# Modulated hybrid layer: convolution branch, sparse attention and squared-ReLU feed-forward

A Trainium2 kernel in Tile, and a series of changes to it. Each change is traced through the code, then its result is given.

The kernel runs one layer over 512 tokens of width 2048: normed and modulated projections, a gated convolution branch, sparse attention with compressed keys, and a feed-forward block. Weights stream from HBM by DMA and are split on ScalarE and VectorE into a high and a low float32r part, and `mm3` accumulates three TensorE matmuls per product in PSUM. Most tensors live in the 29 rotating slots of `mainp`, while `stage`, `attc`, `side`, `pa` and `ffp` are open for only part of the kernel. `Order` records every call with its operands' tile names and column ranges, plans an issue order and emits it. The framework then turns the reads and writes of each tile into semaphore waits, and frees a slot once all accesses to its tile are done.

## The inputs

The reference program's inputs, by name, type and shape:

~~~text
x: float32 [1, 512, 2048]
c: float32 [1, 2048]
w_ada: float32 [1, 2048, 12288]
b_ada: float32 [1, 12288]
norm1_g: float32 [1, 2048]
w_in: float32 [1, 2048, 5656]
conv_w: float32 [1, 3, 1024]
conv_b: float32 [1, 1024]
cmp_pe_k: float32 [1, 32, 128]
cmp_pe_v: float32 [1, 32, 128]
cmp_w1_k: float32 [1, 4096, 256]
cmp_w2_k: float32 [1, 256, 128]
cmp_w1_v: float32 [1, 4096, 256]
cmp_w2_v: float32 [1, 256, 128]
gnorm_conv_g: float32 [1, 1024]
gnorm_attn_g: float32 [1, 1024]
w_out: float32 [1, 2048, 2048]
norm2_g: float32 [1, 2048]
w_ff1: float32 [1, 2048, 8192]
w_ff2: float32 [1, 8192, 2048]
normf_g: float32 [2048]
~~~

## The kernel

This version passes the check below. Parts that the changes do not touch are left out, as marked.

~~~python
import math
from itertools import cycle
from contextlib import ExitStack
import concourse.bass as bass
import concourse.tile as tile
from concourse import mybir
from concourse._compat import with_exitstack
F32 = mybir.dt.float32
F32R = mybir.dt.float32r
BF16 = mybir.dt.bfloat16
AF = mybir.ActivationFunctionType
OP = mybir.AluOpType
AX = mybir.AxisListType
P = 128
T = 512
D = 2048
NK = D // P
HD = 128
NG = 2
NR = 4
NQ = T // P
NCMP = (T - 32) // 16 + 1
EPS = 1e-6
NEG = -1e30
SCALE = HD ** -0.5
BLOB = 1072
SLOT = 1032
NMAIN = 29
NSIDE = 7
NWA = 8
NBANK = 6
SLACK = 4.0
FAST = 395e3
V_BADA, V_N1, V_CW, V_CB, V_GC, V_GA, V_N2, V_NF, V_C, V_ID, V_END = \
    0, 96, 112, 136, 144, 152, 160, 176, 192, 208, 336
C_COS, C_SIN, C_MASK, C_CMASK, C_ROW, C_END = 0, 512, 1024, 1152, 1280, 1281
M_SH1, M_SC1, M_G1, M_SH2, M_SC2, M_G2 = range(6)
class Order:
    RATE = 340e3
    class Node:
        __slots__ = ("i", "eng", "call", "cost", "lag", "size", "preds", "succs", "late", "loose", "born",
                     "begin", "ready", "left", "lane", "slack", "table", "due")
    def __init__(self, tc, tag, count, passes=1):
        self.tc, self.tag, self.count, self.passes = tc, tag, count, passes
        self.lane, self.kept, self.slack, self.table = 0, set(), 0.0, 0
        self.due, self.waits = None, False
        self.nodes, self.past, self.seen, self.rings = [], {}, {}, {}
        self.outer, self.loose = set(), False
        for e in ("tensor", "vector", "scalar", "sync", "gpsimd"):
            setattr(self, e, Order.Engine(self, e, getattr(tc.nc, e)))
    class Engine:
        def __init__(self, order, name, real):
            self.order, self.name, self.real = order, name, real
        def __getattr__(self, op):
            def record(*args, **kw):
                self.order.record(self.name, op, getattr(self.real, op), args, kw)
            return record
    @staticmethod
    def extent(ap):
        pat = list(ap.ap)
        if ap.space == bass.MemoryType.DRAM:
            return ap.name, ap.offset, ap.offset + sum((n - 1) * abs(s) for s, n in pat)
        if ap.space == bass.MemoryType.PSUM:
            return ap.name, 0, T
        lo = ap.offset % pat[0][0] if pat[0][0] else ap.offset
        return ap.name, lo, lo + sum((n - 1) * abs(s) for s, n in pat[1:])
    @staticmethod
    def width(ap):
        n = 1
        for _, c in list(ap.ap)[1:]:
            n *= c
        return n
# ... lines 73 to 142 left out
    def keep(self, tile):
        self.kept.add(tile.name)
    def emit(self):
# ... lines 146 to 164 left out
        for _, i in sorted(best[1]):
            ins = self.tc.keep_in_program_order(nodes[i].call())
            if nodes[i].born:
                if prev is not None:
                    self.tc.add_manual_dep(
# ... lines 170 to 173 left out
    def plan(self, ideal, t, fixed):
# ... lines 175 to 203 left out
        while len(out) < len(nodes):
            best = None
            for e in free:
# ... lines 207 to 211 left out
                for x, k, q in c:
                    at = max(free[e], x.ready + x.slack, wire - 2.0 if x.size else 0.0)
                    if x.born:
                        last = max(rank[n] for n in x.born)
                        if last >= len(given):
                            continue
                        at = max(at, given[last])
                    if x.table and x.table != table:
                        at = max(at, free[e] + 1.28)
# ... lines 221 to 259 left out
def hybrid_layer(ctx: ExitStack, tc: tile.TileContext, a, out):
    nc = tc.nc
    PSUM = bass.MemoryType.PSUM
    consts = ctx.enter_context(tc.tile_pool(name="consts", bufs=1))
    small = ctx.enter_context(tc.tile_pool(name="small", bufs=4))
    mainp = ctx.enter_context(tc.tile_pool(name="mainp", bufs=NMAIN))
    dram = ctx.enter_context(tc.tile_pool(name="dram", bufs=1, space=bass.MemoryType.DRAM))
    front = ExitStack()
    attc = front.enter_context(tc.tile_pool(name="attc", bufs=1))
    stage = front.enter_context(tc.tile_pool(name="stage", bufs=2))
    def slot(dtype=F32, name="m"):
        return mainp.tile([P, SLOT], dtype, name=name, tag="m")
    def pair(dtype=F32, name="m"):
        return slot(dtype, name)[:, :2 * T].rearrange("p (a b) -> p a b", a=2)
    xs = [pair(name="x2") for _ in range(NK // 2)]
    nc = order = Order(tc, xs[0].tensor.tag, NMAIN, passes=6)
    order.waits = True
    ts = [small.tile([P, T], F32, name="t", tag="t", bufs=5) for _ in range(5)]
    scr, temps = ts[0].bitcast(BF16), cycle(ts[1:])
    accums = cycle([small.tile([P, T], F32, name="sacc", tag="acc2k", bufs=2) for _ in range(2)])
    wraw = cycle([stage.tile([P, BLOB], F32, name="raw", bufs=3) for _ in range(3)])
    whl = cycle([[stage.tile([P, BLOB], F32R, name=n) for n in ("wh", "wl")] for _ in range(2)])
    accs = cycle([small.tile([P, 2], F32, name="acc") for _ in range(4)])
    def temp(shape=(P, T), dtype=F32, name=None):
        t = next(temps)[:, :math.prod(shape[1:])].bitcast(dtype)
        if len(shape) == 4:
            return t.rearrange("p (a b c) -> p a b c", b=shape[2], c=shape[3])
        return t if len(shape) == 2 else t.rearrange("p (a b) -> p a b", b=shape[2])
    def accum(name=None):
        return next(accums)
    class lane:
        def __init__(self, n):
            self.n = n
        def __enter__(self):
            self.n, order.lane = order.lane, self.n
        def __exit__(self, *_):
            order.lane = self.n
    class floating:
        def __enter__(self):
            order.loose = True
        def __exit__(self, *_):
            order.loose = False
    def weights(src, cols=1024, spare=False):
        raw = next(wraw)[:, :cols]
        nc.sync.dma_start(out=raw, in_=src)
        wh, wl = (slot(F32R, name="sw") for _ in range(2)) if spare else next(whl)
        wh, wl = wh[:, :cols], wl[:, :cols]
        nc.scalar.activation(wh, raw, AF.Copy)
        nc.vector.tensor_tensor(out=wl, in0=raw, in1=wh.bitcast(F32), op=OP.subtract)
        return wh, wl
    def split(dst, src):
        nc.scalar.activation(dst[:, 0], src, AF.Copy)
        nc.vector.tensor_tensor(out=dst[:, 1], in0=src, in1=dst[:, 0].bitcast(F32), op=OP.subtract)
    def mm3(ps, lh, ll, rh, rl, start, stop, more=False):
        nc.tensor.matmul(ps, lh, rh, start=start, stop=False, skip_group_check=more)
        nc.tensor.matmul(ps, lh, rl, start=False, stop=False, skip_group_check=more)
        nc.tensor.matmul(ps, ll, rh, start=False, stop=stop, skip_group_check=more)
    vec = consts.tile([P, V_END], F32, name="vec")
    order.due = 0.0
    nc.sync.dma_start(out=vec, in_=a["vec"][:, :V_END])
    order.due = None
    ident = vec[:, V_ID:V_END]
    for i in range(NK // 2):
        nc.sync.dma_start(out=xs[i], in_=a["xt"][i])
    cst = attc.tile([P, C_END - C_MASK], F32, name="cst")
    cmask = cst[:, C_CMASK - C_MASK:C_ROW - C_MASK].rearrange("p (b n) -> p b n", b=NQ)
    rowv = cst[:, C_ROW - C_MASK:]
    mask = cst[:, :C_CMASK - C_MASK]
    rot = pair(name="rot")
    cos, sin = rot[:, 0], rot[:, 1]
    ones = consts.tile([P, P], F32, name="ones")
    nc.vector.memset(ones, 1.0)
    eps = consts.tile([P, 1], F32, name="eps")
    nc.vector.memset(eps, EPS)
    mod = consts.tile([P, 96], F32, name="mod")
    aff = consts.tile([P, 2 * NK], F32, name="aff")
    cs = [pair(name="cs") for _ in range(2)]
    sc = small.tile([P, NK], F32, name="sc")
    nc.scalar.activation(sc, vec[:, V_C:V_ID], AF.Tanh, scale=0.5)
    nc.vector.tensor_scalar(sc, sc, 1.0, 0.5, op0=OP.add, op1=OP.mult)
    nc.vector.tensor_tensor(out=sc, in0=sc, in1=vec[:, V_C:V_ID], op=OP.mult)
    order.due = 0.0
    nc.scalar.activation(small.tile([P, 1], F32, name="junk"), eps, AF.Sqrt)
    order.due = None
    part_done = set()
    ring = [slot(name="wa")[:, :1024] for _ in range(NWA)]
    turn = [0]
    def dot(w, i, acc):
        nc.vector.scalar_tensor_tensor(out=scr, in0=w, scalar=1.0, in1=cs[i].rearrange("p a b -> p (a b)"),
                                       op0=OP.mult, op1=OP.mult, accum_out=acc[:, i:i + 1])
    def bias_in(n, acc):
        nc.vector.scalar_tensor_tensor(out=mod[:, n:n + 1], in0=acc[:, 0:1], scalar=acc[:, 1:2],
                                           in1=vec[:, V_BADA + n:V_BADA + n + 1], op0=OP.add, op1=OP.add)
# ... lines 353 to 364 left out
    def col(which, k):
        return mod[:, which * NK + k:which * NK + k + 1]
    def row_norm(bank, square, width, dst, t0=0, t1=NQ):
        total = bank()
        for t in range(t0, t1):
            nc.tensor.matmul(total[:, t:t + 1], square[:, t * P:(t + 1) * P], ones[:, 0:1],
                             start=True, stop=True)
        return row_bcast(bank, total[:, t0:t1], width, dst[:, t0 * P:t1 * P])
    def row_bcast(bank, total, width, dst):
        n = total.shape[-1]
        rs = small.tile([P, NQ], F32, name="rs")[:, :n]
        nc.scalar.activation(rs, total, AF.Sqrt, scale=1.0 / width, bias=eps)
        nc.vector.reciprocal(rs, rs)
        ps = spread(bank, rs)
        if dst is not None:
            nc.scalar.activation(dst, ps[:, :n * P], AF.Copy)
        return ps
    def diagonal(v):
        n = v.shape[-1]
        dg = temp([P, NQ, P], name="dg")[:, :n]
        nc.vector.tensor_tensor(out=dg, in0=ident[:, None, :].to_broadcast([P, n, P]),
                                    in1=v[:, :, None].to_broadcast([P, n, P]), op=OP.mult)
        return dg
    def spread(bank, v):
        n = v.shape[-1]
        dg = diagonal(v)
        ps = bank()
        nc.tensor.matmul(ps[:, :n * P], ones, dg.rearrange("p a b -> p (a b)"), start=True, stop=True)
        return ps
    def modulate(x, k, which, sh):
        t = temp(name="tmod")[:, :x.shape[-1]]
        nc.scalar.activation(t, x, AF.Identity, scale=aff[:, which * NK + k:which * NK + k + 1],
                                 bias=col(sh, k))
        return t
    def scale_col(which, k, sc, g):
        nc.vector.scalar_tensor_tensor(out=aff[:, which * NK + k:which * NK + k + 1], in0=col(sc, k),
                                           scalar=1.0, in1=vec[:, g + k:g + k + 1], op0=OP.add, op1=OP.mult)
    proj = ExitStack()
    side = proj.enter_context(tc.tile_pool(name="side", bufs=NSIDE, reuse_waits="tile"))
    psp = proj.enter_context(tc.tile_pool(name="psp", bufs=8, space=PSUM))
    banks = cycle([psp.tile([P, T], F32, name="ps") for _ in range(8)])
    def bank():
        return next(banks)
    spreads = [spread(bank, sc[:, 4 * i:4 * i + 4]) for i in range(4)]
    total = bank()
    for i in range(NK // 2 - 1):
# ... lines 411 to 430 left out
    def tokens(k, r):
        x = xs[k // 2][:, k % 2]
        if k < 3:
            nc.vector.scalar_tensor_tensor(out=x, in0=r, scalar=aff[:, k:k + 1], in1=x, op0=OP.mult, op1=OP.mult)
            h = side.tile([P, 2, T], F32R, name="h")
# ... lines 436 to 438 left out
        h = side.tile([P, 2, T], F32R, name="h") if k < NSIDE else pair(F32R, name="h_m")
# ... lines 440 to 442 left out
    def low(h, t, sh=None):
        if sh is None:
            nc.vector.tensor_tensor(out=h[:, 1], in0=t, in1=h[:, 0].bitcast(F32), op=OP.subtract)
        else:
            nc.vector.scalar_tensor_tensor(out=h[:, 1], in0=t, scalar=sh, in1=h[:, 0].bitcast(F32), op0=OP.add,
                                               op1=OP.subtract)
        hs.append(h)
    def rope(dst, ps):
        t = pair(name="rt")
        nc.vector.tensor_tensor(out=t[:, 0], in0=ps, in1=cos, op=OP.mult)
        yield 0.65
        nc.vector.tensor_tensor(out=t[0:64, 1], in0=ps[64:128], in1=sin[64:128], op=OP.mult)
        yield 0.65
        nc.vector.tensor_tensor(out=t[64:128, 1], in0=ps[0:64], in1=sin[0:64], op=OP.mult)
        yield 0.65
        nc.vector.tensor_tensor(out=dst, in0=t[:, 0], in1=t[:, 1], op=OP.add)
        yield 0.65
    def rope_split(dst, ps, scale):
        t = temp(name="rs2")
        yield from rope(t, ps)
        nc.scalar.activation(dst[:, 0], t, AF.Copy, scale=scale)
        yield 0.0
        nc.vector.scalar_tensor_tensor(out=dst[:, 1], in0=t, scalar=scale, in1=dst[:, 0].bitcast(F32),
                                           op0=OP.mult, op1=OP.subtract)
        yield 0.65
    kc, kwin = [], []
    kslc = [attc.tile([P, 2, 32 + T], F32R, name=f"kslc{g}") for g in range(NG)]
# ... lines 470 to 501 left out
    def blob(s):
        return weights(a[steps[s][0]][steps[s][1]])
# ... lines 504 to 519 left out
    nc.scalar.activation(small.tile([P, 1], F32, name="junk"), eps, AF.Tanh)
# ... lines 521 to 528 left out
    for s, (name, k) in enumerate(steps[:-1]):
# ... lines 530 to 536 left out
        if s < 3:
            for ww, j in ((wh, 0), (wl, 0), (wh, 1)):
                for n, c in enumerate(cols):
                    nc.tensor.matmul(ps[n], ww[:, c], hs[k][:, j], start=first and ww is wh and j == 0,
                                     stop=last and j == 1)
        else:
            for n, c in enumerate(cols):
                mm3(ps[n], wh[:, c], wl[:, c], hs[k][:, 0], hs[k][:, 1], first, last)
        ready = max(ready, clock) if s < 3 else ready
        ready += 5.6
        if s + 1 < len(steps):
# ... lines 548 to 553 left out
            if s < 3:
                w = blob(s + 1)
                clock += 1.2
        if last:
            for n in range(8):
                if k < 8:
                    if n % 2 == 0:
                        pp = pair(name="part")
                    part[grp, n] = pp[:, n % 2]
                    nc.scalar.activation(part[grp, n], ps[n], AF.Copy)
                else:
                    nc.vector.tensor_tensor(out=part[grp, n], in0=ps[n], in1=part[grp, n], op=OP.add)
# ... lines 566 to 583 left out
    both = [next(banks) for _ in range(8)]
    banks, others = cycle(both[:NBANK]), cycle(both[NBANK:])
    def other():
        return next(others)
# ... lines 588 to 601 left out
    def tick():
        if background:
            try:
                with lane(-1):
                    next(background[0])
            except StopIteration:
                background.pop(0)
    def project(src, tiles):
        ps = bank()
        for half in range(2):
            wh, wl = ahead.pop() if ahead else weights(src(half))
            for j in range(8):
                k = half * 8 + j
                s = slice(j * P, (j + 1) * P)
                mm3(ps, wh[:, s], wl[:, s], tiles[k][:, 0], tiles[k][:, 1], k == 0, k == NK - 1)
            tick()
            more_ada(1)
        return ps
    vcmp = attc.tile([P, NG, 2, P], F32R, name="vcmp")
    cw2 = pair(name="cw2").rearrange("p a b -> p (a b)")[:, :576]
    nc.sync.dma_start(out=cw2, in_=a["vec"][:, V_END:])
    def compress(which, src):
        pe = cw2[:, which * 32:which * 32 + 32]
        w2 = [cw2[:, 64 + (which * 2 + i) * P:64 + (which * 2 + i + 1) * P] for i in range(2)]
        parts = []
        for hf in range(2):
            t = slot(name="ct")
            nc.vector.memset(t[:, 1024:SLOT], 0.0)
            tv = t[:, :1024].rearrange("p (l g n) -> p l g n", g=NG, n=32)
            n = 32 - hf
            for g in range(NG):
                nc.vector.tensor_tensor(
                    out=tv[:, :, g, :n],
                    in0=src[g].rearrange("p (n l) -> p l n", l=16)[:, :, hf:],
                    in1=pe[:, hf * 16:hf * 16 + 16, None].to_broadcast([P, 16, n]), op=OP.add)
            if hf:
                nc.vector.memset(tv[:, :, :, 31:], 0.0)
            hi = slot(F32R, name="chi")
            lo = slot(F32R, name="clo")
            nc.scalar.activation(hi, t, AF.Copy)
            nc.vector.tensor_tensor(out=lo, in0=t, in1=hi.bitcast(F32), op=OP.subtract)
            parts.append((hi, lo))
            if hf:
                w = weights(a["cmp_w1"][which * 8], spare=True)
            yield
        pc = other()
        for blk in range(8):
            wh, wl = w
            hi, lo = parts[blk // 4]
            for j in range(4):
                l = blk * 4 + j
                s = slice(j * 256, (j + 1) * 256)
                m = slice((l % 16) * 64, (l % 16) * 64 + 66)
                mm3(pc[:66, :256], hi[:, m], lo[:, m], wh[:, s], wl[:, s], l == 0, l == 31)
            if blk < 7:
                w = weights(a["cmp_w1"][which * 8 + blk + 1], spare=True)
            yield
        hid = temp([P, 256], name="hid")[:64]
        tt = temp([P, 256], name="htt")[:64]
        nc.scalar.activation(hid, pc[:64, :256], AF.Copy)
        nc.vector.tensor_tensor(out=tt, in0=hid, in1=hid, op=OP.mult)
        nc.vector.tensor_scalar(tt, tt, 0.044715, 1.0, op0=OP.mult, op1=OP.add)
        nc.vector.tensor_tensor(out=tt, in0=tt, in1=hid, op=OP.mult)
        nc.scalar.activation(tt, tt, AF.Tanh, scale=math.sqrt(2.0 / math.pi))
        nc.vector.tensor_scalar(tt, tt, 1.0, 0.5, op0=OP.add, op1=OP.mult)
        nc.vector.tensor_tensor(out=hid, in0=hid, in1=tt, op=OP.mult)
# ... lines 668 to 670 left out
        hidt = temp([P, 2, NG, 32], name="hidt")
        nc.scalar.activation(hidt.rearrange("p i g n -> p (i g n)"), pt[:, :P], AF.Copy)
        yield
        if which == 0:
# ... lines 675 to 692 left out
    for j in range(8):
# ... lines 694 to 706 left out
        if 3 * j >= 8:
            nc.scalar.activation(z, got[0], AF.Copy)
            got[0] = z
        nc.vector.tensor_tensor(out=v, in0=got[1], in1=got[0], op=OP.mult)
# ... lines 711 to 725 left out
    gates = attc.tile([P, NQ, NG, NR, 3], F32, name="gates")
    vv = {}
    for g in range(NG):
        pv = [bank() for _ in range(NQ)]
        for blk in range(4):
            wh, wl = weights(a["w_v"][g * 4 + blk], BLOB)
            more_ada(1)
            for j in range(4):
                k = blk * 4 + j
                s = slice(j * 268, (j + 1) * 268)
                for t in range(NQ):
                    c = slice(t * P, (t + 1) * P)
                    mm3(pv[t][:, :268], hs[k][:, 0, c], hs[k][:, 1, c], wh[:, s], wl[:, s],
                        k == 0, k == NK - 1)
            if g == 0 and blk == 1:
                with floating():
                    row_norm(other, sacc, 1024, rc)
                    nc.scalar.activation(small.tile([P, 1], F32, name="junk"), rc[:, 0:1], AF.Tanh)
# ... lines 744 to 755 left out
    def head(n):
        q = pair(F32R, name="q")
        for _ in rope_split(q, raws[n], SCALE):
            pass
        qs.append(q)
    def mixed(j):
        y = ys[j // 2][:, j % 2]
        nc.vector.scalar_tensor_tensor(out=y, in0=y, scalar=vec[:, V_GC + j:V_GC + j + 1], in1=rc,
                                       op0=OP.mult, op1=OP.mult)
        m = pair(F32R, name="mix")
        split(m, y)
        mix.append(m)
    def between():
        for n in range(NR):
            head(n)
            yield
        for j in range(8):
            mixed(j)
            if j % 2:
                yield
# ... lines 776 to 804 left out
    pa = att.enter_context(tc.tile_pool(name="pa", bufs=8, reuse_waits="tile"))
    pss = att.enter_context(tc.tile_pool(name="pss", bufs=3, space=PSUM, reuse_waits="tile"))
    psv = att.enter_context(tc.tile_pool(name="psv", bufs=1, space=PSUM, reuse_waits="tile"))
    psw = att.enter_context(tc.tile_pool(name="psw", bufs=2, space=PSUM, reuse_waits="tile"))
    pst = att.enter_context(tc.tile_pool(name="pst", bufs=2, space=PSUM, reuse_waits="tile"))
    ssq = attc.tile([P, NG, NQ], F32, name="ssq")
# ... lines 811 to 816 left out
    pws = cycle([psw.tile([P, T], F32, name="pw") for _ in range(2)])
    scores = cycle([pss.tile([P, T], F32, name="s") for _ in range(3)])
    turned = cycle([pst.tile([P, T], F32, name="pt") for _ in range(2)])
    pvs = cycle([psv.tile([P, T], F32, name="pv")])
    ps_ = cycle([pa.tile([P, T], F32, name="p") for _ in range(8)])
    tts = cycle([pa.tile([P, 2, T], F32R, name="tt", bufs=3) for _ in range(3)])
    pcs = cycle([attc.tile([P, NR + 3, 32], F32, name="pc", bufs=2) for _ in range(2)])
    srs = cycle([attc.tile([P, P], F32, name="sr")])
    cols4 = {n: cycle([small.tile([P, NR], F32, name=n) for _ in range(4)]) for n in ("nm", "sm", "cf", "rs")}
    def out_conv(m):
        if m % 2 == 0:
            x1.append(pair(name="x1"))
            order.keep(x1[-1])
            nc.sync.dma_start(out=x1[-1], in_=a["xt"][m // 2])
        ps = next(pws)
        wh, wl = oc[m] if m < 2 else weights(a["w_oc"][m])
        with lane(2):
            for k in range(8):
                s = slice(k * P, (k + 1) * P)
                mm3(ps, wh[:, s], wl[:, s], mix[k][:, 0], mix[k][:, 1], k == 0, k == 7)
        x = x1[m // 2][:, m % 2]
        nc.vector.scalar_tensor_tensor(out=x, in0=ps, scalar=col(M_G1, m), in1=x, op0=OP.mult, op1=OP.add)
    def attention(g, qb):
        L = (qb + 1) * P
# ... lines 841 to 846 left out
        for b in (1, 2):
# ... lines 848 to 852 left out
            for r in range(NR):
# ... lines 854 to 865 left out
                if o:
                    nc.vector.tensor_tensor(out=pc[:, r], in0=s[:, :o], in1=cm, op=OP.add)
                probs[b, r] = p
            nc.vector.reciprocal(cf, sm)
# ... lines 870 to 873 left out
        if L == T:
            s = next(scores)
            with lane(1):
                for r in range(NR):
                    q = qs[g * NR + r]
                    mm3(s[:, r * 32:r * 32 + 32], q[:, 0, qc], q[:, 1, qc], kslc[g][:, 0, :32],
                        kslc[g][:, 1, :32], True, True)
            nc.vector.tensor_tensor(out=pc, in0=s[:, :P].rearrange("p (r n) -> p r n", r=NR),
                                    in1=cm[:, None, :].to_broadcast([P, NR, 32]), op=OP.add)
        nm, sm, cf = (next(cols4[n]) for n in ("nm", "sm", "cf"))
        nc.vector.tensor_reduce(out=nm, in_=pc, axis=AX.X, op=OP.max, negate=True)
        nc.vector.tensor_tensor(out=pc, in0=pc, in1=nm[:, :, None].to_broadcast([P, NR, 32]), op=OP.add)
        nc.scalar.activation(pc, pc, AF.Exp)
        nc.vector.tensor_reduce(out=sm, in_=pc, axis=AX.X, op=OP.add)
        nc.vector.reciprocal(cf, sm)
        if qb == 0:
            nc.vector.scalar_tensor_tensor(out=cf, in0=cf, scalar=rowv, in1=gates[:, qb, g, :, 0],
                                           op0=OP.mult, op1=OP.mult)
        else:
            nc.vector.tensor_tensor(out=cf, in0=cf, in1=gates[:, qb, g, :, 0], op=OP.mult)
        nc.vector.tensor_tensor(out=pc, in0=pc, in1=cf[:, :, None].to_broadcast([P, NR, 32]), op=OP.mult)
        pv = next(pvs)
        for b in (1, 2):
            for kb in range(qb + 1):
# ... lines 898 to 902 left out
                v = vv[g, kb][:, :, (b - 1) * P:b * P]
                mm3(pv, v[:, 0], v[:, 1], tt[:, 0], tt[:, 1], b == 1 and kb == 0, b == 2 and kb == qb)
            if b == 1:
                pt = next(turned)
# ... lines 907 to 910 left out
                split(tt, pt)
                mm3(pv, vcmp[:, g, 0], vcmp[:, g, 1], tt[:, 0], tt[:, 1], False, False)
        sq = temp(name="sq")
        nc.scalar.activation(sq, pv, AF.Square)
        for r in range(NR):
            nc.scalar.activation(ya[g * NR + r][:, qc], pv[:, r * P:(r + 1) * P], AF.Copy)
        sr = next(srs)
        nc.vector.tensor_reduce(out=sr, in_=sq.rearrange("p (r t) -> p t r", r=NR), axis=AX.X, op=OP.add)
# ... lines 919 to 925 left out
    for g in range(NG):
        for r in range(NR):
            if r % 2 == 0:
                y2 = pair(name="ya")
            ya.append(y2[:, r % 2])
        for qb in range(NQ):
            attention(g, qb)
            if g == 0:
                head(NR + qb)
            for _ in range(1 + (g and qb < 3)):
                out_conv(m)
                m += 1
    tot = small.tile([P, NQ], F32, name="tot")
    nc.vector.tensor_tensor(out=tot, in0=ssq[:, 0], in1=ssq[:, 1], op=OP.add)
    ra = accum("rc")
    row_bcast(lambda: next(turned), tot, 1024, ra)
    mixa = []
    for j in range(8):
        y = ya[j]
        nc.vector.scalar_tensor_tensor(out=y, in0=y, scalar=vec[:, V_GA + j:V_GA + j + 1], in1=ra,
                                       op0=OP.mult, op1=OP.mult)
        mt = pair(F32R, name="mixa")
        order.keep(mt)
        split(mt, y)
        mixa.append(mt)
# ... lines 951 to 958 left out
    order.waits = True
    order.table = 2
    ffn = ExitStack()
    ffp = ffn.enter_context(tc.tile_pool(name="ffp", bufs=2, reuse_waits="tile"))
    psf = ffn.enter_context(tc.tile_pool(name="psf", bufs=8, space=PSUM, reuse_waits="tile"))
    HT = T // 2
    rw = cycle([ffp.tile([P, 1024], F32, name="rw", bufs=6) for _ in range(6)])
    gt = cycle([ffp.tile([P, 2, 2, HT], F32R, name="gt", bufs=3) for _ in range(3)])
    gb = cycle([ffp.tile([P, 2, HT], F32R, name="gb", bufs=1)])
    p1s = cycle([ffp.tile([P, HT], F32, name="p1", bufs=3) for _ in range(3)])
    sg = {t: cycle([ffp.tile([P, 1024], d, name="sg", bufs=2) for _ in range(2)])
          for t, d in (("first", F32R), ("sums", F32), ("last", F32R))}
    hl = cycle([ffp.tile([P, 2, 1024], F32R, name="hl", bufs=3) for _ in range(3)])
    banks = cycle([psf.tile([P, T], F32, name="pf") for _ in range(8)])
    LO, HI = slice(0, HT), slice(HT, T)
    halves = (LO, HI)
    whole = slice(0, T)
    def bankf():
        return next(banks)
    def raw_blob(src):
        raw = next(rw)
        nc.sync.dma_start(out=raw, in_=src)
        return raw
    def hl_tile():
        t = next(hl)
        return t[:, 0], t[:, 1]
    def hilo(dst, src, minus=False):
        if minus:
            nc.scalar.activation(dst[0], src, AF.Copy, scale=-1.0)
            nc.vector.scalar_tensor_tensor(out=dst[1], in0=src, scalar=-1.0, in1=dst[0].bitcast(F32),
                                           op0=OP.mult, op1=OP.subtract)
        else:
            nc.scalar.activation(dst[0], src, AF.Copy)
            nc.vector.tensor_tensor(out=dst[1], in0=src, in1=dst[0].bitcast(F32), op=OP.subtract)
        return dst
    def square_into(sacc, xm, c, first):
        if first:
            nc.scalar.activation(sacc[:, c], xm, AF.Square)
        else:
            sq = temp(name="sq")[:, c]
            nc.scalar.activation(sq, xm, AF.Square)
            nc.vector.tensor_tensor(out=sacc[:, c], in0=sacc[:, c], in1=sq, op=OP.add)
    def residual(ps, m, c):
        xm = x1[m // 2][:, m % 2, c]
        nc.vector.scalar_tensor_tensor(out=xm, in0=ps, scalar=col(M_G1, m), in1=xm,
                                       op0=OP.mult, op1=OP.add)
        square_into(sacc, xm, c, m == 0)
    x1d = [dram.tile([P, 2, T], F32, name=f"x1d{i}") for i in range(NK // 2)]
    sacc = accum()
    pm = [bankf() for _ in range(8)]
    for k in range(8):
        wh, wl = oa[k] if k < 2 else hilo(hl_tile(), raw_blob(a["w_oa"][k]))
        for i in range(8):
            s = slice(i * P, (i + 1) * P)
            mm3(pm[i], wh[:, s], wl[:, s], mixa[k][:, 0], mixa[k][:, 1], k == 0, k == 7)
    for i in range(8):
        residual(pm[i][:, whole], i, whole)
# ... lines 1016 to 1018 left out
    for i in range(8):
# ... lines 1020 to 1028 left out
        kept.append(hilo(dst, raw_blob(a["w_oa2"][i])))
    def late_out(hf):
        ps = []
        for i in range(8):
            if i % 2 == 0:
                ps.append(bankf())
            wh, wl = kept[i]
            for k in range(8):
                s = slice(k * P, (k + 1) * P)
                mm3(ps[-1][:, halves[i % 2]], wh[:, s], wl[:, s], mixa[k][:, 0, halves[hf]],
                    mixa[k][:, 1, halves[hf]], k == 0, k == 7)
        for i in range(8):
            c = halves[hf]
            residual(ps[i // 2][:, halves[i % 2]], 8 + i, c)
            if i % 2:
# ... lines 1044 to 1048 left out
    def tslot():
        return slot(F32R, name="tk")[:, :4 * HT].rearrange("p (k h t) -> p k h t", k=2, h=2)
    def tsplit(dst, src):
        nc.scalar.activation(dst[:, :, 0], src, AF.Copy)
        nc.vector.tensor_tensor(out=dst[:, :, 1], in0=src, in1=dst[:, :, 0].bitcast(F32), op=OP.subtract)
    def sub(dst, x, y, op=OP.subtract):
        nc.vector.tensor_tensor(out=dst, in0=x, in1=y, op=op)
    def normed(kp, hf):
        c = halves[hf]
        x = x1[kp]
        t = temp((P, 2, HT), name="xr")
        nc.vector.tensor_tensor(out=t, in0=x[:, :, c], in1=r2[:, None, c].to_broadcast([P, 2, HT]),
                                op=OP.mult)
        for u in range(2):
            k = 2 * kp + u
            nc.scalar.activation(x[:, u, c], t[:, u], AF.Identity, scale=aff[:, NK + k:NK + k + 1],
                                 bias=col(M_SH2, k))
    def half_norm(hf, dst):
        with floating():
            row_norm(bankf, sacc, D, dst, 2 * hf, 2 * hf + 2)
    def low_tokens():
        for kp in range(8):
            normed(kp, 0)
            for u, i in ((0, B1), (1, B2)):
                if kp % 2 == 0:
                    tok[i][kp // 2] = tslot()
                split(tok[i][kp // 2][:, kp % 2], x1[kp][:, u, LO])
# ... lines 1076 to 1095 left out
    def operands(raw, minus=False):
        a11, a21, a22, a12 = raw
        s1, s2 = [next(sg["sums"]) for _ in range(2)]
        sub(s1, a21, a22, OP.add)
        sub(s2, s1, a11, OP.add)
        yield hilo(hl_tile(), a11)
        yield hilo(hl_tile(), s2)
        yield hilo(hl_tile(), s1, minus)
        yield hilo(hl_tile(), a12)
        sub(a21, a21, a11, OP.add)
        yield hilo(hl_tile(), a21)
        sub(s2, s2, a12, OP.add)
        yield hilo(hl_tile(), s2)
        yield hilo(hl_tile(), a22)
    def run(ps, w, toks, first, last, base=0, n=8, c=LO):
        wh, wl = w
        for k in range(n):
            s = slice((base + k) * P, (base + k + 1) * P)
            t = toks[k // 2][:, k % 2]
            mm3(ps[:, c], wh[:, s], wl[:, s], t[:, 0], t[:, 1], first and k == 0, last and k == n - 1, True)
    CHAIN = {B1: ("a", True, False), U6: ("b", True, False), T5: ("c", True, False),
             B2: ("a", False, True), T7: ("b", False, False), B3: ("c", False, True),
             T4: ("b", False, True)}
    gd = [[[dram.tile([P, 2, 2, HT], F32R, name=f"g{f}_{i}_{j}") for j in range(2)] for i in range(7)]
          for f in range(8)]
    g12d = [dram.tile([P, 2, 2, HT], F32R, name=f"g7_{j}") for j in range(2)]
# ... lines 1122 to 1136 left out
    def ff1(p):
        raw = [raw_blob(a["w_f1"][p, b]) for b in range(4)]
        ps = {}
        x, y = temp((P, 2, HT), name="gx"), temp((P, 2, HT), name="gy")
        for i, w in enumerate(operands(raw, True)):
            ch, first, last = CHAIN[i]
            if first:
                ps[ch] = bankf()
            run(ps[ch], w, tok[i], first, True)
            b = ps[ch][:, :HT]
            if i == B1:
                p1 = next(p1s)
                nc.scalar.activation(p1, b, AF.Copy)
            elif i == U6:
                sub(y[:, 1], p1, b)
            elif i == T5:
                sub(y[:, 0], b, p1, OP.add)
            elif i == B2:
                nc.scalar.activation(x[:, 0], b, AF.Relu)
            elif i == T7:
                sub(y[:, 0], b, y[:, 0])
            elif i == B3:
                sub(y[:, 1], b, y[:, 1], OP.add)
                nc.scalar.activation(y, y, AF.Relu)
                nc.scalar.activation(y, y, AF.Square)
            elif i == T4:
                sub(x[:, 1], b, p1)
                nc.scalar.activation(x[:, 1], x[:, 1], AF.Relu)
        nc.scalar.activation(x, x, AF.Square)
        outcome(p, x, y, [temp((P, 2, HT), name="gz") for _ in range(2)])
    A11, A21, A22, A12 = range(4)
    NP = 3
# ... lines 1169 to 1190 left out
    def results_of(p):
        x, y, z, v = [temp((P, 2, HT)) for _ in range(4)]
        for u in range(2):
            nc.scalar.activation(x[:, u], results[p, u][:, LO], AF.Relu)
            sub(y[:, 1 - u], firsts[p, u], results[p, u][:, HI], OP.add)
        nc.scalar.activation(x, x, AF.Square)
        nc.scalar.activation(y, y, AF.Relu)
        nc.scalar.activation(y, y, AF.Square)
        outcome(p, x, y, (z, v))
    def part(n):
        p, b, i, u, hf, first = plan[n]
        if hf == 0 and first:
            results[p, u] = bankf()
        run(results[p, u], made[stay.get(n, n)], tok[i], first, True, c=halves[hf])
        if i == B1:
            firsts[p, u] = spare[:, (2 * p + u) * HT:(2 * p + u + 1) * HT] if p < 2 \
                else next(p1s)
            nc.scalar.activation(firsts[p, u], results[p, u][:, LO], AF.Copy)
        for m in makes.get(n, ()):
            make(m)
# ... lines 1211 to 1213 left out
    late_out(1)
    for n in range(5):
        make(n)
    for n in range(12):
        part(n)
    half_norm(1, r2)
    high_tokens()
    for n in range(12, 24):
        part(n)
        if n in (17, 19, 23):
            results_of({17: 2, 19: 0, 23: 1}[n])
    for p in range(NP, 32):
        ff1(p)
    ngate = consts.tile([P, NK], F32, name="ngate")
    nc.vector.tensor_scalar(ngate, mod[:, M_G2 * NK:], -1.0, None, op0=OP.mult)
    sacc = accum()
    rf = accum("rc")
    x1 = []
    base = []
    def update(m, c, src, neg=False):
        xm = x1[m // 2][:, m % 2, c]
        gate = ngate[:, m:m + 1] if neg else col(M_G2, m)
        nc.vector.scalar_tensor_tensor(out=xm, in0=src, scalar=gate, in1=xm, op0=OP.mult, op1=OP.add)
    def final(m, c):
        nonlocal lastsq
        xm = x1[m // 2][:, m % 2, c]
        if (m, c) == (NK - 1, LO):
            lastsq = temp(name="sq")[:, c]
            nc.scalar.activation(lastsq, xm, AF.Square)
        else:
            square_into(sacc, xm, c, m == (c == HI))
        nc.scalar.activation(xm, xm, AF.Copy, scale=vec[:, V_NF + m:V_NF + m + 1])
    lastsq = None
    def finish(hf):
        c = halves[hf]
        if hf:
            with floating():
                row_norm(bankf, sacc, D, rf, 2, 4)
            r = rf[:, None, c]
        else:
            rs = small.tile([P, NQ], F32, name="rs")[:, :2]
# ... lines 1255 to 1262 left out
        for k in range(NK // 2):
            xk = x1[k][:, :, c]
            y = xk if hf else slot(name="o")[:, :2 * HT].rearrange("p (a b) -> p a b", a=2)
            nc.vector.tensor_tensor(out=y, in0=xk, in1=r.to_broadcast([P, 2, HT]), op=OP.mult)
            (nc.scalar if k % 2 and hf == 0 else nc.sync).dma_start(out=out[hf, k], in_=y)
    def shared(mp):
        update(2 * mp, HI, base[mp])
        update(2 * mp + 1, HI, base[mp], True)
        update(2 * mp + 1, LO, base[mp], True)
    def residual_pairs():
        nonlocal temps
        for k in range(len(x1), len(x1) + 2):
            x1.append(pair(name="x1"))
            nc.sync.dma_start(out=x1[k], in_=x1d[k])
        if len(base) < len(x1):
            for e in ([next(temps) for _ in range(2)] if base else [spare]):
                base.extend(e[:, j * HT:(j + 1) * HT] for j in range(e.shape[1] // HT))
            if len(base) > 4:
                temps = cycle([next(temps) for _ in range(3)])
    def plain(q):
        g12 = [tslot() for _ in range(2)]
# ... lines 1284 to 1287 left out
        for b in (0, 3, 1, 2):
            dst = hl_tile() if b != 2 else [next(sg["last"]) for _ in range(2)]
            w[b] = hilo(dst, raw_blob(a["w_f2"][28 + q, b]))
        for hf, toks in ((1, (g12, tok[B3])), (0, (tok[B1], tok[B2]))):
            for u, blobs in ((0, (0, 3)), (1, (1, 2))):
                for j in range(2):
# ... lines 1294 to 1296 left out
                    m = 2 * (2 * q + j) + u
                    update(m, halves[hf], ps[:, :HT])
                    final(m, halves[hf])
            finish(hf)
    for f in range(8):
        for i in range(7):
            for j in range(2):
                tok[i][j] = tslot()
                nc.sync.dma_start(out=tok[i][j].bitcast(F32), in_=gd[f][i][j].bitcast(F32))
            if f == 0 and i == T5:
                residual_pairs()
        last = f == 7
        for q in range(3 if last else 4):
            raw = [raw_blob(a["w_f2"][4 * f + q, b]) for b in range(4)]
            ps = [{}, {}]
            for i, w in enumerate(operands(raw)):
                if f == 0 and q < 3 and i == B2:
                    residual_pairs()
                ch, first, end = CHAIN[i]
                for j in range(2):
                    mp = 2 * q + j
                    m = 2 * mp
                    if first:
                        ps[j][ch] = bankf()
                    run(ps[j][ch], w, tok[i], first, True, 4 * j, 4)
                    b = ps[j][ch][:, :HT]
                    if i == B1:
                        if f == 0:
                            nc.scalar.activation(base[mp], b, AF.Copy)
                        else:
                            sub(base[mp], b, base[mp], OP.add)
                        if last:
                            shared(mp)
                    elif i == U6:
# ... lines 1331 to 1333 left out
                    elif i == B2:
                        update(m, LO, b)
                        if last:
                            final(m, LO)
                    elif i == T7:
                        update(m + 1, HI, b)
                        if last:
                            final(m + 1, HI)
                    elif i == B3:
                        update(m, HI, b)
                        if last:
                            final(m, HI)
                    else:
                        update(m + 1, LO, b)
                        if last:
                            final(m + 1, LO)
    plain(3)
    order.emit()
    ffn.close()
def _shape_constants(np):
# ... lines 1354 to 1363 left out
    n = np.arange(32)
    for b in range(NQ):
        ok = (16 * n[None, :] + 31 <= b * P + i[:, None]) & (n[None, :] < NCMP)
        cst[:, C_CMASK + b * 32:C_CMASK + (b + 1) * 32] = np.where(ok, 0.0, NEG)
# ... lines 1368 to 1372 left out
    def tiles(w):
        k, n = w.shape
        h = k // 1024
        return w.reshape(h, 8, P, n // P, P).transpose(3, 0, 2, 1, 4).reshape(h * n // P, P, 1024)
    def cols(v):
        return v.reshape(-1, P).T
    def quads(w):
        w = w.reshape(-1, 2, 2, P, 1024)
        return np.stack([w[:, 0, 0], w[:, 1, 0], w[:, 1, 1], w[:, 0, 1]], axis=1)
# ... lines 1382 to 1409 left out
OUT_SHAPE = (2, NK // 2, P, 2, T // 2)
def unpack(out):
    return out.transpose(0, 4, 1, 3, 2).reshape(1, T, D)
def kernel(**inputs):
# ... lines 1414 to 1419 left out
    args = {k[3:]: nc.dram_tensor(k, v.shape, mybir.dt.from_np(v.dtype), kind="ExternalInput").ap()
            for k, v in arrays.items()}
    out = nc.dram_tensor("out", OUT_SHAPE, F32, kind="ExternalOutput").ap()
# ... lines 1423 to 1427 left out
~~~

## The check

Each version is built for the chip and then run in the instruction-level simulator with its race detector on. The run must end, and the outputs must be finite and agree with the reference within bounds. A version can fail by a data race (a PSUM bank conflict among them), a semaphore race, a deadlock, NaN or inf, wrong values, a read of memory that it has not written, or a refusal by the build. The simulator fills memory that was never written with NaN and refuses most reads of bytes that still belong to an earlier tile. Tile gives a tile its slot at its first write; tiles of one tag take their slots in the order in which the code first writes them, while other ready work may be reordered; a deadlock over slots is found when the kernel is built.

## Change 1, to the kernel above

~~~diff
--- before.py
+++ after.py
@@ -24,11 +24,12 @@
 NEG = -1e30
 SCALE = HD ** -0.5
 BLOB = 1072
-SLOT = 1032
+SLOT = 1024
 NMAIN = 29
 NSIDE = 7
 NWA = 8
 NBANK = 6
+NSHIFT = 8
 SLACK = 4.0
 FAST = 395e3
 V_BADA, V_N1, V_CW, V_CB, V_GC, V_GA, V_N2, V_NF, V_C, V_ID, V_END = \
@@ -278,7 +279,7 @@
     scr, temps = ts[0].bitcast(BF16), cycle(ts[1:])
     accums = cycle([small.tile([P, T], F32, name="sacc", tag="acc2k", bufs=2) for _ in range(2)])
     wraw = cycle([stage.tile([P, BLOB], F32, name="raw", bufs=3) for _ in range(3)])
-    whl = cycle([[stage.tile([P, BLOB], F32R, name=n) for n in ("wh", "wl")] for _ in range(2)])
+    whl = cycle([[stage.tile([P, BLOB + 16], F32R, name=n) for n in ("wh", "wl")] for _ in range(2)])
     accs = cycle([small.tile([P, 2], F32, name="acc") for _ in range(4)])
     def temp(shape=(P, T), dtype=F32, name=None):
         t = next(temps)[:, :math.prod(shape[1:])].bitcast(dtype)
@@ -314,6 +315,7 @@
         nc.tensor.matmul(ps, lh, rh, start=start, stop=False, skip_group_check=more)
         nc.tensor.matmul(ps, lh, rl, start=False, stop=False, skip_group_check=more)
         nc.tensor.matmul(ps, ll, rh, start=False, stop=stop, skip_group_check=more)
+    consts.tile([P, 32], F32, name="gap")
     vec = consts.tile([P, V_END], F32, name="vec")
     order.due = 0.0
     nc.sync.dma_start(out=vec, in_=a["vec"][:, :V_END])
@@ -334,7 +336,7 @@
     mod = consts.tile([P, 96], F32, name="mod")
     aff = consts.tile([P, 2 * NK], F32, name="aff")
     cs = [pair(name="cs") for _ in range(2)]
-    sc = small.tile([P, NK], F32, name="sc")
+    sc = small.tile([P, NK], F32, name="sc", bufs=1)
     nc.scalar.activation(sc, vec[:, V_C:V_ID], AF.Tanh, scale=0.5)
     nc.vector.tensor_scalar(sc, sc, 1.0, 0.5, op0=OP.add, op1=OP.mult)
     nc.vector.tensor_tensor(out=sc, in0=sc, in1=vec[:, V_C:V_ID], op=OP.mult)
@@ -620,13 +622,16 @@
     vcmp = attc.tile([P, NG, 2, P], F32R, name="vcmp")
     cw2 = pair(name="cw2").rearrange("p a b -> p (a b)")[:, :576]
     nc.sync.dma_start(out=cw2, in_=a["vec"][:, V_END:])
+    edges = [[attc.tile([P, 66], F32R, name=f"edge{i}{j}") for j in range(2)] for i in range(2)]
+    for e in edges:
+        for x in e:
+            nc.vector.memset(x[:, 64:].bitcast(F32), 0.0)
     def compress(which, src):
         pe = cw2[:, which * 32:which * 32 + 32]
         w2 = [cw2[:, 64 + (which * 2 + i) * P:64 + (which * 2 + i + 1) * P] for i in range(2)]
         parts = []
         for hf in range(2):
             t = slot(name="ct")
-            nc.vector.memset(t[:, 1024:SLOT], 0.0)
             tv = t[:, :1024].rearrange("p (l g n) -> p l g n", g=NG, n=32)
             n = 32 - hf
             for g in range(NG):
@@ -640,6 +645,9 @@
             lo = slot(F32R, name="clo")
             nc.scalar.activation(hi, t, AF.Copy)
             nc.vector.tensor_tensor(out=lo, in0=t, in1=hi.bitcast(F32), op=OP.subtract)
+            last = edges[hf]
+            nc.scalar.activation(last[0][:, :64], t[:, 960:], AF.Copy)
+            nc.vector.tensor_tensor(out=last[1][:, :64], in0=t[:, 960:], in1=last[0][:, :64].bitcast(F32), op=OP.subtract)
             parts.append((hi, lo))
             if hf:
                 w = weights(a["cmp_w1"][which * 8], spare=True)
@@ -652,7 +660,8 @@
                 l = blk * 4 + j
                 s = slice(j * 256, (j + 1) * 256)
                 m = slice((l % 16) * 64, (l % 16) * 64 + 66)
-                mm3(pc[:66, :256], hi[:, m], lo[:, m], wh[:, s], wl[:, s], l == 0, l == 31)
+                ch, cl = (hi[:, m], lo[:, m]) if l % 16 < 15 else edges[blk // 4]
+                mm3(pc[:66, :256], ch, cl, wh[:, s], wl[:, s], l == 0, l == 31)
             if blk < 7:
                 w = weights(a["cmp_w1"][which * 8 + blk + 1], spare=True)
             yield
@@ -935,7 +944,7 @@
             for _ in range(1 + (g and qb < 3)):
                 out_conv(m)
                 m += 1
-    tot = small.tile([P, NQ], F32, name="tot")
+    tot = small.tile([P, NQ], F32, name="tot", bufs=1)
     nc.vector.tensor_tensor(out=tot, in0=ssq[:, 0], in1=ssq[:, 1], op=OP.add)
     ra = accum("rc")
     row_bcast(lambda: next(turned), tot, 1024, ra)
@@ -968,7 +977,9 @@
     p1s = cycle([ffp.tile([P, HT], F32, name="p1", bufs=3) for _ in range(3)])
     sg = {t: cycle([ffp.tile([P, 1024], d, name="sg", bufs=2) for _ in range(2)])
           for t, d in (("first", F32R), ("sums", F32), ("last", F32R))}
-    hl = cycle([ffp.tile([P, 2, 1024], F32R, name="hl", bufs=3) for _ in range(3)])
+    HLW = 2048 + 16 * (NSHIFT - 1)
+    hl = cycle([(j, ffp.tile([P, HLW], F32R, name="hl", bufs=3)) for j in range(3)])
+    shift = [0]
     banks = cycle([psf.tile([P, T], F32, name="pf") for _ in range(8)])
     LO, HI = slice(0, HT), slice(HT, T)
     halves = (LO, HI)
@@ -980,8 +991,9 @@
         nc.sync.dma_start(out=raw, in_=src)
         return raw
     def hl_tile():
-        t = next(hl)
-        return t[:, 0], t[:, 1]
+        j, t = next(hl)
+        lo = (16 * shift[0] - j * HLW) % (16 * NSHIFT)
+        return t[:, lo:lo + 1024], t[:, lo + 1024:lo + 2048]
     def hilo(dst, src, minus=False):
         if minus:
             nc.scalar.activation(dst[0], src, AF.Copy, scale=-1.0)
~~~

The change narrows SLOT to 1024, feeds the last 66-column compress operands from new `edges` tiles, sets `sc` and `tot` to one buffer, adds a `gap` tile, and widens the `whl` and `hl` tiles, with `hl_tile` returning offset windows. Two things are to be checked: whether both windows from `hl_tile` stay inside HLW columns, and whether every column of `edges` that `mm3` reads holds the current `compress` data or zero.

`HLW` is 2048 + 16·7 = 2160 columns, and `lo` is taken modulo 16·8 = 128. Since 2160 is 16·135, `lo` is a multiple of 16 and at most 112. With `shift[0]` at 0 the three tiles get `lo` = 0, 16 and 32. The second window ends at `lo + 2048`, which is 2080 here and 2160 at most, so both windows stay inside the tile.

At `l` = 15 and 31 `mm3` takes `edges[0]` and `edges[1]`. Columns 64 and 65 are zeroed once, and `compress` writes only `[:, :64]`. With `SLOT` at 1024, `t[:, 960:]` is 64 columns, and `tv` with its memset at index 31 covers all 1024 columns of `t`. Both fills are recorded before the block loop, so the matmuls wait for them. `tick` advances only `background[0]` until it ends, so a second call's fills come after the first call's reads and wait on them. Every edge column read is therefore current or zero.

`sc` and `tot` are each one `tile()` call outside any loop, so one buffer holds each. The `gap` tile is bound to no name, so no call accesses it. With `attc` and `pa` open the printed tiles come to 211,200 bytes per partition. Beside `ffp` they are 118,784 in `mainp`, 2,592 in `consts`, 15,200 in `small` and 76,096 in `ffp`: 212,672 in all, under the about 208 KiB, 212,992, that the Trainium skill's SBUF page gives as usable.

Verdict: it passes the check.

Result: the version passed the check.

## Change 2, to the kernel above

~~~diff
--- before.py
+++ after.py
@@ -24,7 +24,7 @@
 NEG = -1e30
 SCALE = HD ** -0.5
 BLOB = 1072
-SLOT = 1032
+SLOT = 1024
 NMAIN = 29
 NSIDE = 7
 NWA = 8
@@ -620,13 +620,16 @@
     vcmp = attc.tile([P, NG, 2, P], F32R, name="vcmp")
     cw2 = pair(name="cw2").rearrange("p a b -> p (a b)")[:, :576]
     nc.sync.dma_start(out=cw2, in_=a["vec"][:, V_END:])
+    edges = [[attc.tile([P, 66], F32R, name=f"edge{i}{j}") for j in range(2)] for i in range(2)]
+    for e in edges:
+        for x in e:
+            nc.vector.memset(x[:, 64:].bitcast(F32), 0.0)
     def compress(which, src):
         pe = cw2[:, which * 32:which * 32 + 32]
         w2 = [cw2[:, 64 + (which * 2 + i) * P:64 + (which * 2 + i + 1) * P] for i in range(2)]
         parts = []
         for hf in range(2):
             t = slot(name="ct")
-            nc.vector.memset(t[:, 1024:SLOT], 0.0)
             tv = t[:, :1024].rearrange("p (l g n) -> p l g n", g=NG, n=32)
             n = 32 - hf
             for g in range(NG):
@@ -640,6 +643,9 @@
             lo = slot(F32R, name="clo")
             nc.scalar.activation(hi, t, AF.Copy)
             nc.vector.tensor_tensor(out=lo, in0=t, in1=hi.bitcast(F32), op=OP.subtract)
+            last = edges[hf]
+            nc.scalar.activation(last[0][:, :64], t[:, 960:], AF.Copy)
+            nc.vector.tensor_tensor(out=last[1][:, :64], in0=t[:, 960:], in1=last[0][:, :64].bitcast(F32), op=OP.subtract)
             parts.append((hi, lo))
             if hf:
                 w = weights(a["cmp_w1"][which * 8], spare=True)
@@ -652,7 +658,8 @@
                 l = blk * 4 + j
                 s = slice(j * 256, (j + 1) * 256)
                 m = slice((l % 16) * 64, (l % 16) * 64 + 66)
-                mm3(pc[:66, :256], hi[:, m], lo[:, m], wh[:, s], wl[:, s], l == 0, l == 31)
+                ch, cl = (hi[:, m], lo[:, m]) if l % 16 < 15 else edges[blk // 4]
+                mm3(pc[:66, :256], ch, cl, wh[:, s], wl[:, s], l == 0, l == 31)
             if blk < 7:
                 w = weights(a["cmp_w1"][which * 8 + blk + 1], spare=True)
             yield
~~~

The change narrows SLOT to 1024, drops the memset of the tail of `t`, and supplies the operand at `l % 16 == 15` from four persistent 66-column `edges` tiles. Two things are to be checked: whether every remaining access to a `slot` tile stays within 1024 columns, and whether `edges[hf]` keeps one `compress` call's data until that call's last `mm3` has read it.

`pair` cuts its slot to `:2 * T`, which is 1024 columns. `ring` and `weights` with `spare=True` cut to 1024, `tslot` to 4·256 = 1024, and the `o` tile in `finish` to 512. In `compress`, `tv` covers 16·2·32 = 1024 columns, and `hi`, `lo` and `t` are used whole at equal width. The last window still taken from `hi` and `lo` is `l % 16` = 14, columns 896 to 961. These accesses all fit in 1024.

The four `edges` tiles have distinct names, so each has its own slot in `attc`. A call fills `edges[0]` at `hf` = 0 and `edges[1]` at `hf` = 1, both before the block loop, and reads them at `blk` 3 and 7. The fill of 64 columns overlaps the 66-column read in the same tile, so the matmuls wait for it. `compress` is a generator, and `tick` advances only `background[0]` until it ends. The next call's fill is thus recorded after `l` = 31, and as a write after a read it waits for those matmuls. Columns 64 and 65 keep the one memset's zeros.

Verdict: it passes the check.

Result: the version passed the check.

## Change 3, on top of change 1

~~~diff
--- before.py
+++ after.py
@@ -1235,6 +1235,7 @@
         if n in (17, 19, 23):
             results_of({17: 2, 19: 0, 23: 1}[n])
     for p in range(NP, 32):
+        shift[0] = p % NSHIFT
         ff1(p)
     ngate = consts.tile([P, NK], F32, name="ngate")
     nc.vector.tensor_scalar(ngate, mod[:, M_G2 * NK:], -1.0, None, op0=OP.mult)
@@ -1319,6 +1320,7 @@
                 residual_pairs()
         last = f == 7
         for q in range(3 if last else 4):
+            shift[0] = (4 * f + q) % NSHIFT
             raw = [raw_blob(a["w_f2"][4 * f + q, b]) for b in range(4)]
             ps = [{}, {}]
             for i, w in enumerate(operands(raw)):
~~~

The change sets `shift[0]` from the block index before each `ff1(p)` and each `f`, `q` iteration, so `hl_tile` returns windows at varying offsets. Two things are to be checked: whether `lo + 2048` stays within HLW for every `shift[0]` and `j`, and whether a write to a moved window of an `hl` tile waits for matmuls still reading an overlapping earlier window.

`HLW` is 2160 = 16·135, so 16·`shift[0]` − `j`·2160 is a multiple of 16 for every integer pair, and the modulus 128 leaves `lo` in {0, 16, …, 112}. The second window ends at `lo + 2048`, at most 2160. Every window therefore lies inside the tile. `hilo` writes both 1024-column windows, and `run` reads slices up to column 8·128 = 1024 of each, so nothing outside the current write is read.

The three `hl` tiles are created once, in three slots, and `hl_tile` cycles through them, so a tile is rewritten on the third call after. In `ff1` and the `f`, `q` loops, `run` for one operand is recorded before `operands` resumes, so the older matmuls always precede the new write. A moved first window, such as columns 16 to 1039, overlaps both the old first window and an old second window starting at 1024. `extent` describes an operand by tile name and column range, and the framework tracks accesses of the tile, not of the view object. The ScalarE copy and VectorE subtract hence wait for matmuls that read the overlapping columns.

Verdict: it passes the check.

Result: the version passed the check.

## Change 4, on top of change 2

~~~diff
--- before.py
+++ after.py
@@ -643,9 +643,6 @@
             lo = slot(F32R, name="clo")
             nc.scalar.activation(hi, t, AF.Copy)
             nc.vector.tensor_tensor(out=lo, in0=t, in1=hi.bitcast(F32), op=OP.subtract)
-            last = edges[hf]
-            nc.scalar.activation(last[0][:, :64], t[:, 960:], AF.Copy)
-            nc.vector.tensor_tensor(out=last[1][:, :64], in0=t[:, 960:], in1=last[0][:, :64].bitcast(F32), op=OP.subtract)
             parts.append((hi, lo))
             if hf:
                 w = weights(a["cmp_w1"][which * 8], spare=True)
~~~

The change removes the activation and the subtract that fill columns 0 to 63 of the `edges[hf]` tiles, while `mm3` still takes its operands from `edges` at `l % 16 == 15`. Two things are to be checked: whether columns 64 and 65 of `edges` are zero when read, and whether columns 0 to 63 hold the split of `t[:, 960:]` when `mm3` reads them.

The memset loop zeroes `x[:, 64:]` of each of the four 66-column tiles, so columns 64 and 65 are written. `compress` does not write them, and the matmuls that read them come after the memset. Those two columns are zero when read.

Columns 0 to 63 had two writers in the version it starts from, the activation into `last[0][:, :64]` and the subtract into `last[1][:, :64]`, and both lines are gone. The choice `edges[blk // 4]` stays. For `l` = 0 to 14 `mm3` takes windows of `hi` and `lo`, the last ending at column 961, all written. At `blk` = 3, `j` = 3, `l` is 15, and the operands become `edges[0]`. The first matmul of that `mm3` has `lh` = `edges[0][0]`, the tile named `edge00`, and reads all 66 columns, of which 64 were never written. That is the first read of any `edges` tile.

The fault is not only one of the simulator's rule. Stationary columns 0 to 63 feed rows 0 to 63 of `pc`, which `hid` copies, so on a chip stale bytes would stand in for the split of `t[:, 960:]`.

Verdict: it reads memory that it has not written, or goes out of bounds.

Result: the version read memory that it had not written, or went out of bounds.

~~~text
RuntimeError: Attempt to read data for sbuf tensor edge00_178 (id: 98) accessed memory that's partially uninitialized
~~~
